# A change to a kernel

A Trainium2 kernel in raw Bass. Each change is traced through the code before it is run; then its result is given, and at the end why.

## The inputs

From the reference program:

~~~python
D_MODEL = 1024
BATCH = 1
SEQ = 512
DEPTH = 1
CHUNK = 64
POOL_GROUPS = 4
POOL_WINDOWS = (2, 4, 8, 16)
POOL_WIDTH = D_MODEL // 2
POOL_GROUP_DIM = POOL_WIDTH // POOL_GROUPS
SB_HEAD_DIM = 64
SB_HEADS = D_MODEL // 128
SB_WIDTH = SB_HEADS * SB_HEAD_DIM
SB_BLOCK = 128
MEM_LEN = 256
X_HEADS = 4
X_HEAD_DIM = D_MODEL // 16
X_WIDTH = X_HEADS * X_HEAD_DIM
N_BRANCHES = 3
D_FF = -(-8 * D_MODEL // (3 * 256)) * 256
RMS_EPS = 1e-6
IN_WIDTH = POOL_WIDTH + 3 * SB_WIDTH + X_WIDTH + N_BRANCHES * D_MODEL
DEPTH_2 = 2
N_MIXERS = 2
N_HGRN_LAYERS = (DEPTH_2 + 1) // 2
N_MLA_LAYERS = DEPTH_2 // 2
HGRN_EXPAND = 128
HGRN_HEADS = D_MODEL // HGRN_EXPAND
HGRN_VDIM = D_MODEL // HGRN_HEADS
HGRN_CHUNK = 64
MLA_HEADS = D_MODEL // 128
MLA_NOPE = 128
MLA_ROPE = 64
MLA_QK_HEAD = MLA_NOPE + MLA_ROPE
MLA_V_HEAD = 128
MLA_Q_LORA = D_MODEL // 4
MLA_KV_LORA = D_MODEL // 4
ROPE_THETA = 10000.0
Q_BLOCK = 128
D_FF_2 = 2816
FFN_CONV = 3
_drawn_inputs = setup_inputs
def setup_inputs(seed=0):
    out = dict(first_inputs(seed))
    for name, value in second_inputs(seed + 1).items():
        if name != "x":
            out[name + "_2"] = value
    return out
def setup_inputs(seed=0):
    import zlib
    import numpy as np
    out = dict(_drawn_inputs(seed))
    spreads = {}
    factors = {'pool_scale': 3.601,
     'norm_mem': 8.0,
     'norm_mix_post': 3.002,
     'norm_ffn_pre': 2.834,
     'norm_ffn_post': 4.221,
     'norm_mix_2': 5.392,
     'norm_ffn_2': 4.335,
     'hgrn_out_norm_2': 7.423,
     'mla_q_a_norm_2': 8.0,
     'mla_kv_a_norm_2': 8.0,
     'mla_q_norm_2': 8.0,
     'mla_k_norm_2': 8.0,
     'ffn_conv_b_2': 8.0}
    for name, (base, spread) in spreads.items():
        noise = np.random.default_rng([zlib.crc32(name.encode()), seed]).standard_normal(out[name].shape)
        drawn = base * np.exp(spread * noise) if base else spread * noise
        out[name] = __import__('jax').numpy.asarray(drawn.astype(out[name].dtype))
    for name, factor in factors.items():
        out[name] = (out[name] * factor).astype(out[name].dtype)
    return out
~~~

## The kernel

This version passes the check below. Parts that the changes do not touch are left out, as marked.

~~~python
from contextlib import ExitStack
import numpy as np
import concourse.bass as bass
from concourse import mybir
P = 128
S = 512
D = 1024
KD = D // P
M = 256
FF = 2816
NFF = FF // P
GROUPS = (12, NFF - 12)
EPS = 1e-6
NEG = -1.0e30
TB = S // P
TILE = S
# ... lines 17 to 24 left out
LEVELS = (64, 32, 16, 8, 4, 2, 1)
ZOFF = (0, 512, 1024, 896)
ZW = 1280
# ... lines 28 to 52 left out
    def mark(self, *event):
        self.n += 1
        assert self.table.setdefault(event, self.n) == self.n, event
        return self.sem, 1
    def at(self, *event):
        return self.sem, self.table[event] if self.counted else 0
class NoInstruction:
    def then_inc(self, sem, by):
        return self
# ... lines 62 to 71 left out
    def wait_ge(self, sem, value):
        if self.real and self.met.get(id(sem), 0) < value:
            self.met[id(sem)] = value
            self.op.wait_ge(sem, value)
# ... lines 76 to 79 left out
class Memory:
# ... lines 81 to 95 left out
        self.rstd = sb("rstd", TILE)
        self.rstd2 = self.big[:, 19 * TILE:20 * TILE]
        self.small = sb("small", 64)
        self.g_bank = ctx.enter_context(nc.psum_tensor("ps_gemm", [P, 4 * 512], F32))
        self.a_bank = ctx.enter_context(nc.psum_tensor("ps_attend", [P, 4 * 512], F32))
        self.T = Signal(sem("s_tensor_done"))
        self.A = Signal(sem("s_scalar_done"))
        self.V = Signal(sem("s_vector_done"))
# ... lines 104 to 117 left out
    def col(self, name, k=0, n=1):
        c = COL[name] + k
        return self.par[:, c:c + n]
    def gb(self, b, w=512, off=0):
        return self.g_bank[:, b * 512 + off:b * 512 + off + w]
    def ab(self, b, w=512, off=0):
        return self.a_bank[:, b * 512 + off:b * 512 + off + w]
    def bank(self, b, w=512):
# ... lines 126 to 152 left out
def unit_of(m, *event):
    return m.U.table[event] - 1
def high_to(m, s, u):
    while s.unit <= min(u, m.n_units - 1):
        high(m, s)
# ... lines 158 to 167 left out
        ins = t.op.matmul(out, m.wh[:, c:c + P], xl, start=False, stop=stop and n == len(pairs) - 1,
                          skip_group_check=True)
# ... lines 170 to 175 left out
        ins = products(m, t, out, base, pairs, start=q == 0, stop=q == 3)
# ... lines 177 to 189 left out
def pe_wide(m, t, kb, events, xh, xl, bank=None, half=()):
    bank = bank or m.gb
# ... lines 192 to 194 left out
        ins = products(m, t, tokens(bank(b), half), base, [(kb, tokens(xh[:, sl], half), tokens(xl[:, sl], half))],
                       start=kb == 0 and half != (1,), stop=kb == KD - 1)
# ... lines 197 to 203 left out
    s.op.activation(out, ps, ACT.Ln, bias=m.col("eps"), scale=1.0 / size).then_inc(*m.A.mark(*event, "ln"))
    s.wait_ge(*m.A.at(*event, "ln"))
    s.op.activation(out, out, ACT.Exp, scale=-0.5).then_inc(*m.A.mark(*event))
def pe_split_sum(m, t, event, out, ones, parts):
    for n, x in enumerate(parts):
        ins = t.op.matmul(out, ones, x, start=n == 0, stop=n == 1, skip_group_check=True)
    ins.then_inc(*m.T.mark(*event))
def act_operand(m, s, stage, j, src, hi, gain, width=TILE):
    s.op.activation(hi, src, ACT.Identity, scale=gain).then_inc(*m.A.mark(stage, "high", j))
    act_square(m, s, stage, j, src, width)
def act_square(m, s, stage, j, src, width=TILE):
# ... lines 215 to 224 left out
def dve_operand(m, v, stage, j, src, hi, lo, gain, width=TILE):
# ... lines 226 to 240 left out
def pe_norm_start(m, t, stage, events):
    if stage == "hgrn":
        t.wait_ge(*m.A.at("ffn0out", "rstd", 1))
    for kb, half in pieces(stage):
# ... lines 245 to 247 left out
        pe_wide(m, t, kb, events, m.nh, m.nl, half=half)
# ... lines 249 to 267 left out
def act_norm_start(m, s, stage, first):
    first = unit_of(m, *first)
    high_to(m, s, first + WIDE + (3 if stage == "ffn0" else 1))
    s.tables(LOGEXP)
    s.wait_ge(*m.T.at(stage, "total"))
    act_rstd(m, s, (stage, "rstd"), m.rstd[:, :], m.ab(3), D)
    if not stage.startswith("ffn"):
        high_to(m, s, first + 2 * WIDE - (stage == "hgrn"))
        s.ahead = True
def dve_scaled(m, v, dst, ps, scale=1.0):
    if scale == 1.0:
# ... lines 279 to 284 stand in the diff
    ins.then_inc(*m.T.mark(*event))
MEMORY_PARTS = ((0, 2), (2, 4), (4, 8))
def memory_part(j):
    return [a <= j < b for a, b in MEMORY_PARTS].index(True)
def memory_tiles(m, j):
    mem = m.big[:, 4 * TILE:8 * TILE]
# ... lines 291 to 296 stand in the diff
        for kb in range(KD):
            if j == 0:
                t.wait_ge(*m.V.at("first", "low"))
                if kb == KD // 2:
                    take_unit(m, t)
            _, hi, lo = memory_tiles(m, kb)
            t.wait_ge(*m.V.at("mem", "low", kb))
            ins = products(m, t, m.ab(j // 2, M, (j % 2) * M), base, [(kb, hi, lo)], start=kb == 0 and j % 2 == 0,
# ... lines 305 to 319 left out
def act_start(m, s):
    def highs(stage, tiles):
        for j in tiles:
            (src, hi, _), gain = start_tile(m, stage, j)
            s.wait_ge(*((m.s_x[j // 2], 16) if stage == "in" else (m.s_mem[memory_part(j)], 16)))
            s.op.activation(hi, src, ACT.Identity, scale=gain).then_inc(*m.A.mark(stage, "high", j))
# ... lines 326 to 333 left out
    for half in range(2):
        sl = slice(half * UNIT // 2, (half + 1) * UNIT // 2)
        ins = s.op.activation(m.wh[:, sl], m.raw[:, sl], ACT.Copy)
        if half == 0:
            ins.then_inc(*m.A.mark("first", "high"))
# ... lines 339 to 352 left out
def dve_start(m, v):
# ... lines 354 to 357 left out
    def weights(units):
        for u in units:
            sl = slice(u % SLOTS * UNIT, (u % SLOTS + 1) * UNIT)
            v.wait_ge(m.s_hi, u + 1)
            v.op.tensor_tensor(m.wl[:, sl], m.raw[:, sl], m.wh[:, sl].bitcast(F32), ALU.subtract).then_inc(m.s_lo, 1)
    def sums(stage, out):
        for j in range(1, KD):
            v.wait_ge(*m.A.at(stage, "square", j))
            if j > 1:
# ... lines 367 to 372 stand in the diff
    lows("mem", range(1))
    sl = slice(UNIT // 2, UNIT)
    v.wait_ge(m.s_hi, 1)
    v.op.tensor_tensor(m.wl[:, sl], m.raw[:, sl], m.wh[:, sl].bitcast(F32), ALU.subtract).then_inc(m.s_lo, 1)
# ... lines 377 to 384 left out
def dve_memory_values(m, v):
    v.wait_ge(*m.A.at("mem", "rstd"))
# ... lines 387 to 393 left out
def act_memory_values(m, s):
    s.wait_ge(*m.T.at("mem", "values"))
    s.op.activation(m.big[:, 4 * M:6 * M], m.ab(2), ACT.Copy).then_inc(*m.A.mark("mem", "values"))
# ... lines 397 to 400 left out
    src, dst = p, a
    for _ in range(g + 1):
        src, dst = dst, (b if dst is a else a)
    return p, a, b, src, dst
def pe_pool(m, t, g):
    bank = pool_bank(g)
    *_, src, _ = pool_tiles(m, g)
    t.wait_ge(*m.V.at("pool", "mixed", g))
    t.op.matmul(m.gb(bank), m.col("w_mix", g * P, P), src, start=True, stop=True).then_inc(*m.T.mark("pool", g))
# ... lines 410 to 413 left out
    s.op.activation(dst, m.gb(pool_bank(g)), ACT.Identity, scale=m.col("pool_scale", g))\
# ... lines 415 to 433 left out
    src, dst = p, a
# ... lines 435 to 441 left out
        src, dst = dst, (b if dst is a else a)
# ... lines 443 to 450 left out
def pe_cross(m, t):
    keys, vals, xq, prob, pt = cross_tiles(m)
    def tile(tb, half):
        bank = pool_bank(tb + 1)
# ... lines 455 to 460 left out
    def scores(tb):
# ... lines 462 to 472 left out
    for tb in range(TB):
# ... lines 474 to 515 left out
def act_cross(m, s):
    _, _, _, prob, pt = cross_tiles(m)
# ... lines 518 to 525 left out
    for tb in range(TB):
# ... lines 527 to 529 left out
        for h in range(4):
            ins = s.op.activation(prob[:, h * M:(h + 1) * M], m.a_bank[:, h * M:(h + 1) * M], ACT.Exp,
                                  bias=nb[:, h:h + 1], scale=0.125, accum_out=sm[:, h:h + 1])
# ... lines 533 to 572 left out
    for tb in range(TB):
# ... lines 574 to 609 left out
        ins = s.op.activation(stick_stacks(m, hh)[1][rows[0 if own else 1], :], q[rows[0], :], ACT.Copy)
# ... lines 611 to 616 left out
        ins = s.op.activation(stick_stacks(m, hh)[0][own, :], k[own, :], ACT.Copy)
# ... lines 618 to 633 left out
        ins = v.op.tensor_tensor(keys[other, :], k[own, :], keys[own, :].bitcast(F32), ALU.subtract)
# ... lines 635 to 656 left out
        ins = t.op.matmul(zb[:, ZOFF[kb]:ZOFF[kb] + P], ident, mask, start=False, stop=False, skip_group_check=True)
# ... lines 658 to 682 left out
    for half in range(2):
# ... lines 684 to 730 left out
    s.op.activation(x, x, ACT.Exp, scale=-1.0).then_inc(*m.A.mark("stick", "exp", i, hh))
    s.wait_ge(*m.A.at("stick", "exp", i, hh))
    s.op.activation(x, x, ACT.Ln, bias=m.col("one")).then_inc(*m.A.mark("stick", "ln", i, hh))
# ... lines 734 to 744 left out
def act_stick(m, s, i):
    vtok = stick_tiles(m)[3]
    keep = [m.rstd2, m.ss[:, :]]
    first = unit_of(m, "stick", "v", i) - 2
# ... lines 749 to 887 left out
def pe_project_mix(m, t):
    hi, lo = m.bigr[:, 0:8 * TILE], m.bigr[:, 8 * TILE:16 * TILE]
# ... lines 890 to 896 left out
    for half in range(2):
# ... lines 898 to 912 left out
def pe_half_total(m, t, stage, half):
    t.wait_ge(*m.V.at(stage, "sum", KD - 1, half))
    pe_sum_over_partitions(m, t, (stage, "total", half), half_total(m, stage, half), tokens(m.ss[:, :], (half,)))
# ... lines 916 to 928 left out
def act_project_mix(m, s):
    first = unit_of(m, "mixed", 0)
# ... lines 931 to 953 left out
    return m.bank(j) if stage == "hgrn" and j >= WIDE else m.big_tile(j)
def act_post_norm(m, s, before, stage, gain):
    late = fourth_unit(m, stage)
    for n, (j, half) in enumerate(pieces(stage)):
        src, hi, _ = residual_tile(m, j)
        s.wait_ge(*m.V.at(stage, "residual", j, *half))
        s.op.activation(tokens(hi, half), tokens(src, half), ACT.Identity, scale=m.col(gain, j))\
# ... lines 961 to 983 left out
def dve_last_branch(m, v, post_gain):
    j, h, f = KD - 1, residual_tile(m, KD - 1)[0], m.big_tile(KD - 1)
    for half in ((0,), (1,)):
        v.op.scalar_tensor_tensor(out=tokens(f, half), in0=last_mixed(m, *half), scalar=m.col(post_gain, j),
                                  in1=tokens(m.rstd2, half), op0=ALU.mult, op1=ALU.mult)\
            .then_inc(*m.V.mark("ffn0", "branch", j, *half))
    v.wait_ge(*m.V.at("ffn0", "branch", j, 1))
    v.op.tensor_tensor(h, h, f, ALU.add).then_inc(*m.V.mark("ffn0", "residual", j))
def dve_post_norm(m, v, before, stage, post_gain, gain):
    todo = pieces(stage)
    def low(j, half):
        if stage == "hgrn" and j >= GPSIMD_LOWS:
            return
        src, hi, lo = (tokens(x, half) for x in residual_tile(m, j))
        v.wait_ge(*m.A.at(*piece_event(stage, "high", j, half)))
        v.op.scalar_tensor_tensor(out=lo, in0=src, scalar=m.col(gain, j), in1=hi.bitcast(F32), op0=ALU.mult,
                                  op1=ALU.subtract).then_inc(*m.V.mark(*piece_event(stage, "low", j, half)))
    if stage == "ffn0":
        low(*todo[0])
    for n, (j, half) in enumerate(todo):
# ... lines 1004 to 1012 left out
    if stage == "ffn0":
        dve_unit_low(m, v, fourth_unit(m, stage))
    if stage == "hgrn":
        for j in range(1, VECTOR_SUMS + 1):
# ... lines 1017 to 1019 left out
            v.op.tensor_tensor(m.ss[:, :], m.ss[:, :], square_place(m, j), ALU.add).then_inc(*m.V.mark(stage, "sum", j))
    else:
        for j in range(1, KD):
            dve_square_sum(m, v, stage, j)
# ... lines 1024 to 1030 stand in the diff
    v.wait_ge(m.s_lo, u)
    v.op.tensor_tensor(m.wl[:, sl], m.raw[:, sl], m.wh[:, sl].bitcast(F32), ALU.subtract).then_inc(m.s_lo, 1)
def ffn_first(n, g, idx, half):
# ... lines 1034 to 1044 left out
def pe_down_bank_free(m, t, n, g, b):
# ... lines 1046 to 1050 left out
    elif g:
        t.wait_ge(*m.A.at(stage, "kept", 0, b))
    else:
        t.wait_ge(*m.A.at(stage, "rstd"))
# ... lines 1055 to 1113 left out
def act_ffn(m, s, n):
# ... lines 1115 to 1119 left out
    for g, count in enumerate(GROUPS):
        s.tables(SILU)
        for idx in range(count):
            for half in range(2):
                y, c = ffn_y(m, n, idx, half), 22 * half + tile0 + idx
                s.wait_ge(*m.V.at(stage, "scaled", g, idx, half))
                if n:
# ... lines 1127 to 1130 left out
                    s.op.activation(y, m.sq_tile(half), ACT.Identity, bias=m.col(f"conv_b{n - 1}", c),
                                    scale=m.col(f"conv_w{n - 1}", 88 + c)).then_inc(*m.A.mark(stage, "tap2", g, idx, half))
# ... lines 1133 to 1148 left out
        for j in range(KD):
            if n == 0 and g == 0:
                s.wait_ge(*ffn_out(m, stage, g, j))
                s.op.activation(m.big_tile(j), m.bank(j), ACT.Copy).then_inc(*m.A.mark(stage, "kept", g, j))
# ... lines 1153 to 1161 left out
            elif n == 1 and g:
                h, hi, _ = residual_tile(m, j)
# ... lines 1164 to 1167 left out
        for half in range(2):
            act_half_rstd(m, s, "ffn0out", half)
def dve_ffn(m, v, n):
# ... lines 1171 to 1175 left out
    for g, count in enumerate(GROUPS):
        for idx in range(count):
# ... lines 1178 to 1180 left out
            for half in range(2):
# ... lines 1182 to 1185 left out
                if n:
# ... lines 1187 to 1191 left out
                    v.op.scalar_tensor_tensor(out=y[:, 2:S], in0=u[:, 0:S - 2], scalar=w(0), in1=y[:, 2:S], op0=ALU.mult,
                                              op1=ALU.add).then_inc(*m.V.mark(stage, "tap0", g, idx, half))
# ... lines 1194 to 1196 left out
            hi, lo = ffn_operand(m, idx)
            v.wait_ge(*m.A.at(stage, "high", g, idx))
            v.op.tensor_tensor(lo, x, hi.bitcast(F32), ALU.subtract).then_inc(*m.V.mark(stage, "low", g, idx))
        if n == 1 and g == 0:
            dve_rope(m, v)
        for j in range(KD):
            f, (h, _, _) = m.big_tile(j), residual_tile(m, j)
            if n == 0 and g:
                out = branch_tile(m, "hgrn", j)
                v.wait_ge(*ffn_out(m, stage, g, j))
                v.wait_ge(*m.A.at(stage, "kept", 0, KD - 1))
                if j < KD - 1:
                    v.op.tensor_tensor(out, f, m.bank(j), ALU.add).then_inc(*m.V.mark(stage, "kept", g, j))
# ... lines 1210 to 1215 left out
            elif n:
# ... lines 1217 to 1219 left out
                v.op.tensor_tensor(h, h, m.bank(j), ALU.add).then_inc(*m.V.mark(stage, "residual", g, j))
        tile0 += count
def dve_last_kept(m, v):
    f, ps = m.big_tile(KD - 1), m.bank(KD - 1)
    for half in range(2):
        out = tokens(ps, (half,))
        v.op.tensor_tensor(out, tokens(f, (half,)), out, ALU.add).then_inc(*m.V.mark("ffn0", "kept", 1, KD - 1, half))
        if half == 0:
            dve_square_sum(m, v, "ffn0out", KD - 2)
            dve_half_sum(m, v, "ffn0out", 0)
# ... lines 1230 to 1237 stand in the diff
    v.op.tensor_tensor(h, h, ps, ALU.add).then_inc(*m.V.mark(stage, "residual", j))
    for k in ((j - 1,) if j < KD - 1 else (j - 1, j)):
        if k >= 0:
            src, hi, lo = residual_tile(m, k)
            dve_operand(m, v, stage, k, src, hi, lo, m.col(gain, k))
def pe_fourth_tile(m, t, stage, tile, quarters):
# ... lines 1244 to 1246 left out
    ins = products(m, t, m.gb(3), base, pairs, start=not begun, stop=begun)
    if begun:
        ins.then_inc(*m.U.mark(stage, "projected", WIDE))
# ... lines 1250 to 1253 left out
        pe_tile(m, t, (stage, "projected", j), m.gb(j % 4), *rest)
    for j in (4, 5, 6):
        t.wait_ge(*m.V.at(stage, "residual", j))
def act_project_out(m, s, stage, gain):
    first = unit_of(m, stage, "projected", 0)
    for j in range(KD):
        high_to(m, s, first + max(j + 3, 4))
        h, hi, _ = residual_tile(m, j)
# ... lines 1262 to 1266 left out
def dve_raw_bounds(m, v):
    raw = m.col("hgrn_lb", 0, 8)
    v.op.tensor_tensor(m.small[:, 24:32], raw, raw, ALU.subtract).then_inc(*m.V.mark("bounds", "raw"))
# ... lines 1270 to 1312 left out
def pe_attend(m, t, i):
    x = Head(m, i)
    bank = out_bank(m, i)
# ... lines 1316 to 1324 left out
        ins = t.op.matmul(bank[:, (c + 1) * P:(c + 1) * P + b - a], x.vtok[:, c * P:(c + 1) * P], x.cross[:, a:b], start=False,
                          stop=c == 2, skip_group_check=True)
# ... lines 1327 to 1329 left out
def pe_finish(m, t, i):
    hi, lo, ones = head_squares(m)
# ... lines 1332 to 1367 left out
    for kk, qq, out, first in ((kb[:, 0:P], qf[:, P:2 * P], 0, 1), (x.k0, qf[:, 2 * P:3 * P], 128, 0),
                               (x.k0, x.q3, 256, 0), (kb[:, P:2 * P], qf[:, 2 * P:3 * P], 384, 0),
                               (kb[:, P:2 * P], x.q3, 512, 1), (kb[:, 2 * P:3 * P], qf[:, 3 * P:4 * P], 640, 0)):
        ins = t.op.matmul(m.ab(1, P, out), kk, qq, start=bool(first), stop=False, skip_group_check=True)
    ins.then_inc(*m.T.mark("hgrn", "cross", i))
def pe_head(m, t, i):
# ... lines 1374 to 1378 left out
        pe_tile(m, t, ("hgrn", "f", i + 1), f_bank(m, i + 1), m.nh, m.nl)
    def q_tile(quarters):
        t.wait_ge(*(m.A.at("hgrn", "o", i - 1) if i else m.V.at("hgrn", "q", 0)))
        pe_tile(m, t, ("hgrn", "q", i + 1), m.gb(1), m.nh, m.nl, quarters)
# ... lines 1383 to 1385 left out
        pe_tile(m, t, ("hgrn", "g", i), m.gb(3), m.nh, m.nl, quarters)
    def v_tile(quarters):
        t.wait_ge(*m.A.at("hgrn", "vtok", i))
        pe_tile(m, t, ("hgrn", "v", i + 1), m.gb(2), m.nh, m.nl, quarters)
# ... lines 1390 to 1430 left out
    for n in range(4, len(LEVELS)):
# ... lines 1432 to 1434 left out
                pe_project_step(m, t, n - 1)
        elif i:
# ... lines 1437 to 1442 stand in the diff
        t.wait_ge(*m.A.at("hgrn", "o", KD - 2))
        t.wait_ge(*m.A.at("hgrn", "vtok", KD - 1))
    pe_wide(m, t, kb, [("ffn1", "projected", j) for j in range(WIDE)], m.bigr[:, 0:8 * TILE], m.bigr[:, 8 * TILE:16 * TILE])
# ... lines 1446 to 1458 left out
def act_attend(m, s, i):
# ... lines 1460 to 1465 left out
    s.op.activation(x.o, out_bank(m, i), ACT.Copy).then_inc(*m.A.mark("hgrn", "o", i))
    if i < KD - 1:
        s.wait_ge(*m.A.at("hgrn", "head_square", i))
        s.op.activation(head_squares(m)[0], m.ss[:, :], ACT.Copy).then_inc(*m.A.mark("hgrn", "square_high", i))
# ... lines 1470 to 1475 left out
def act_high_out(m, s, i):
    s.wait_ge(*m.V.at("hgrn", "gated", i))
    s.op.activation(m.high_tile(i), Head(m).o, ACT.Copy).then_inc(*m.A.mark("hgrn", "high_out", i))
# ... lines 1479 to 1486 left out
    s.op.activation(tmp, tmp, ACT.Exp, scale=-1.0).then_inc(*m.A.mark("hgrn", "f_exp", i))
    s.wait_ge(*m.A.at("hgrn", "f_exp", i))
    s.op.activation(tmp, tmp, ACT.Ln, bias=m.col("one")).then_inc(*m.A.mark("hgrn", "f_ln", i))
    s.wait_ge(*m.A.at("hgrn", "f_ln", i))
    s.op.activation(tmp, tmp, ACT.Exp, scale=-1.0).then_inc(*m.A.mark("hgrn", "f", i))
# ... lines 1492 to 1499 left out
    s.op.activation(tile, tile, ACT.Silu).then_inc(*m.A.mark("hgrn", what, i))
# ... lines 1501 to 1563 left out
    before = level_before(i, n, 4)
# ... lines 1565 to 1567 left out
    v.op.tensor_tensor(x1, g1, mid, ALU.subtract).then_inc(*m.V.mark("hgrn", "distances", i, n))
# ... lines 1569 to 1574 left out
    v.op.tensor_tensor(xs, xs, left_and_right(x.pair, w), ALU.mult).then_inc(*m.V.mark("hgrn", "factors", i, n))
# ... lines 1576 to 1594 left out
    v.op.tensor_scalar(x.key, x.tmp, -1.0, 1.0, ALU.mult, ALU.add).then_inc(*m.V.mark("hgrn", "key", i))
    v.op.tensor_scalar(x.tmp, x.tmp, 2.0 ** -63, None, ALU.max).then_inc(*m.V.mark("hgrn", "forget", i))
# ... lines 1597 to 1633 left out
    v.op.tensor_tensor(x.o, x.o, x.sg, ALU.mult).then_inc(*m.V.mark("hgrn", "gated", i))
# ... lines 1635 to 1641 left out
    v.op.tensor_tensor(x.qf, x.qs, x.eg, ALU.mult).then_inc(*m.V.mark("hgrn", "qf", i))
    v.wait_ge(*m.A.at("hgrn", "to_end", i))
    v.op.tensor_tensor(x.kb, x.kb, x.key, ALU.mult).then_inc(*m.V.mark("hgrn", "decayed", i))
# ... lines 1645 to 1648 left out
def dve_head_square_low(m, v, i):
    hi, lo, _ = head_squares(m)
# ... lines 1651 to 1653 left out
    v.op.tensor_tensor(lo, m.ss[:, :], hi.bitcast(F32), ALU.subtract).then_inc(*m.V.mark("hgrn", "square_low", i))
# ... lines 1655 to 1731 left out
def dve_rope(m, v):
# ... lines 1733 to 1747 left out
    v.op.tensor_scalar(k, k, magic, None, ALU.subtract).then_inc(*m.V.mark("rope", "reduced", 0))
# ... lines 1749 to 1757 left out
    v.op.tensor_scalar(cos, cos, -2.0, 1.0, ALU.mult, ALU.add).then_inc(*m.V.mark("rope"))
MLA_SIZE = 192
R64 = slice(0, 64)
SOFF = (896, 1024, 512, 0)
class Latent:
    def __init__(self, m, h=0):
        t = m.big_tile
        self.kr, self.krsq, self.krot = t(0), t(1), t(2)
        self.qrr, self.kn, self.krn = t(5 + h % 2), t(7), t(9)
        parts = lambda k: (m.nh[:, k * TILE:(k + 1) * TILE], m.nl[:, k * TILE:(k + 1) * TILE])
        self.q_parts, self.k_parts, self.kr_parts = parts(1 + h % 2), parts(5), parts(6)
# ... lines 1769 to 1774 stand in the diff
        self.squares = [t(5), t(6), t(3), t(4)]
        self.values = [m.rstd2, m.rstd[:, :], t(8), t(10), t(0), t(17), m.sq_tile(1), m.col("scan_keep", 0, S)]
        self.probs = [m.big[:, 12 * TILE + o:12 * TILE + o + w] for o, w in ((0, 128), (128, 256), (384, 384), (768, 512))]
        self.pt = m.big[:, 12 * TILE + ZW:12 * TILE + 2 * ZW]
        self.ident, self.mask = m.nl[:, 0:P], m.nl[:, P:2 * P]
        self.high = lambda k: m.high_tile(k)
        self.low = lambda k: m.high_tile(4 + k)
R128 = slice(64, 128)
# ... lines 1783 to 1794 left out
def act_latent_rstd(m, s, j, out, bank):
    s.wait_ge(*m.T.at("mla", "total_in", j))
    s.op.activation(out, m.ab(bank), ACT.Ln, bias=m.col("eps2"), scale=1.0 / 256).then_inc(*m.A.mark("mla", "ln_in", j))
    s.wait_ge(*m.A.at("mla", "ln_in", j))
    s.op.activation(out, out, ACT.Exp, scale=-0.5).then_inc(*m.A.mark("mla", "rstd_in", j))
def act_latent(m, s):
    x = Latent(m)
    first = unit_of(m, "mla", "in", 0)
# ... lines 1803 to 1807 left out
    def parts(j):
        s.wait_ge(*m.V.at("mla", "normed_in", j))
        s.op.activation(x.high(j), x.latent[j], ACT.Copy).then_inc(*m.A.mark("mla", "high_in", j))
# ... lines 1811 to 1829 left out
def dve_latent(m, v):
# ... lines 1831 to 1862 left out
    v.wait_ge(*m.A.at("mla", "rstd"))
# ... lines 1864 to 1873 left out
def act_key_rope(m, s):
    x = Latent(m)
    s.wait_ge(*m.T.at("mla", "key_rope"))
    s.op.activation(x.krot, m.gb(3), ACT.Copy).then_inc(*m.A.mark("mla", "key_rope"))
# ... lines 1878 to 1880 left out
def pe_front(m, t, h):
    x = Latent(m)
# ... lines 1883 to 1888 stand in the diff
        else:
            t.wait_ge(*m.V.at("mla", "normed_in", FRONT_BANK[name]))
# ... lines 1891 to 1894 left out
def act_front(m, s, h):
    x = Latent(m, h)
    for name in front_order(h):
        s.wait_ge(*m.U.at("mla", "front", name, h))
        if name == "k":
            if h:
                s.wait_ge(*m.T.at("mla", "total_k", h - 1))
            s.op.activation(x.sqk, m.gb(2), ACT.Square).then_inc(*m.A.mark("mla", "square_k", h))
        elif name == "q":
# ... lines 1904 to 1949 stand in the diff
    x = Latent(m, h)
    s.wait_ge(*m.T.at("mla", "total_k", h))
    s.wait_ge(*(m.V.at("mla", "k_rope", h - 1) if h else m.V.at("mla", "normed_in", 3)))
    act_rstd(m, s, ("mla", "rstd_k", h), x.rk, m.gb(3), MLA_SIZE)
# ... lines 1954 to 1960 stand in the diff
    x = Latent(m, h)
    v.wait_ge(*m.A.at("mla", "rstd_k", h))
    v.op.scalar_tensor_tensor(out=x.kn, in0=m.gb(2), scalar=m.col("g_k", 0), in1=x.rk, op0=ALU.mult, op1=ALU.mult)\
# ... lines 1964 to 1966 left out
    v.op.tensor_tensor(x.krn, x.krot, x.rk, ALU.mult).then_inc(*m.V.mark("mla", "k_rope", h))
def act_rotary_high(m, s, h):
    x = Latent(m, h)
    s.wait_ge(*m.V.at("mla", "r_sum", h))
    if h > 1:
        s.wait_ge(*m.T.at("mla", "scores", h - 2, 1))
    s.op.activation(x.r_stack[R64, :], x.qrr[R64, :], ACT.Copy).then_inc(*m.A.mark("mla", "r_high", h))
def dve_rotary_low(m, v, h):
    x = Latent(m, h)
    v.wait_ge(*m.A.at("mla", "r_high", h))
    v.op.tensor_tensor(x.r_stack[R128, :], x.qrr[R64, :], x.r_stack[R64, :].bitcast(F32), ALU.subtract)\
        .then_inc(*m.V.mark("mla", "r_low", h))
def act_key_high(m, s, h):
    x = Latent(m, h)
    if h:
        s.wait_ge(*m.T.at("mla", "scores", h - 1, 1))
    s.wait_ge(*m.V.at("mla", "normed", h))
# ... lines 1984 to 1994 stand in the diff
    for tb in blocks:
        bank = m.ab(tb)
        if half:
            t.wait_ge(*m.A.at("mla", "values", half - 1, tb))
# ... lines 1999 to 2002 left out
        else:
            t.wait_ge(*m.A.at("mla", "rstd"))
        t.wait_ge(*m.V.at("mla", "low_in", 3))
        for kb in range(2):
            c = base + kb * 4 * P
            hi, lo = (part(2 + kb)[:, tb * P:(tb + 1) * P] for part in (x.high, x.low))
# ... lines 2009 to 2011 left out
        ins.then_inc(*(m.U if tb == TB - 1 else m.T).mark("mla", "values", half, tb))
    if TB - 1 in blocks:
        t.unit += 1
def act_values(m, s, half, blocks):
    x = Latent(m)
    for tb in blocks:
        s.wait_ge(*(m.U if tb == TB - 1 else m.T).at("mla", "values", half, tb))
        s.op.activation(x.values[4 * half + tb], m.ab(tb), ACT.Copy)\
            .then_inc(*m.A.mark("mla", "values", half, tb))
def pe_scores(m, t, h):
    x = Latent(m, h)
# ... lines 2023 to 2029 stand in the diff
    for qb in (3, 2, 0, 1):
        n = (qb + 1) * P
# ... lines 2032 to 2037 stand in the diff
        t.op.matmul(out, q_lo[:, qb * P:n], k_hi[:, 0:n], start=False, stop=False, skip_group_check=True)
        for keys in x.kr_parts:
            t.op.matmul(out, x.r_stack[:, qb * P:n], keys[:, 0:n], start=False, stop=False, skip_group_check=True)
        ins = t.op.matmul(m.ab(0, P, SOFF[qb] + qb * P), x.ident, x.mask, start=False, stop=True, skip_group_check=True)
        if qb != 2:
            ins.then_inc(*m.T.mark("mla", "scores", h, qb))
def act_softmax(m, s, h):
    x = Latent(m, h)
    nb, sm = m.small[:, 4:8], m.small[:, 8:12]
    for qb in (3, 2, 0, 1):
        s.wait_ge(*m.V.at("mla", "bias", h, 0 if qb == 2 else qb))
        if h:
            s.wait_ge(*m.T.at("mla", "probs", h - 1))
        s.op.activation(x.probs[qb], m.ab(0, (qb + 1) * P, SOFF[qb]), ACT.Exp, bias=nb[:, qb:qb + 1],
                        scale=x.rq[:, qb:qb + 1], accum_out=sm[:, qb:qb + 1]).then_inc(*m.A.mark("mla", "exp", h, qb))
def dve_maxima(m, v, h):
    x = Latent(m, h)
    mx, nb = (m.small[:, o:o + TB] for o in (0, 4))
    v.wait_ge(*m.A.at("mla", "rq", h))
    for qb in (3, 2, 0, 1):
        v.wait_ge(*m.T.at("mla", "scores", h, 0 if qb == 2 else qb))
        v.op.tensor_reduce(mx[:, qb:qb + 1], m.ab(0, (qb + 1) * P, SOFF[qb]), AX_X, ALU.max)\
            .then_inc(*m.V.mark("mla", "max", h, qb))
        v.wait_ge(*m.V.at("mla", "max", h, qb))
        v.op.scalar_tensor_tensor(out=nb[:, qb:qb + 1], in0=mx[:, qb:qb + 1], scalar=-1.0, in1=x.rq[:, qb:qb + 1],
                                  op0=ALU.mult, op1=ALU.mult).then_inc(*m.V.mark("mla", "bias", h, qb))
# ... lines 2064 to 2072 left out
def pe_probs(m, t, h):
    x = Latent(m)
    t.wait_ge(*m.V.at("mla", "probs", h))
    for qb in range(TB):
        for kb in range(qb + 1):
            ins = t.op.transpose(m.ab(0, P, ZOFF[kb] + (qb - kb) * P), x.probs[qb][:, kb * P:(kb + 1) * P],
                                 m.col("ident", 0, P))
    ins.then_inc(*m.T.mark("mla", "probs", h))
def act_probs(m, s, h):
    x = Latent(m)
# ... lines 2083 to 2089 stand in the diff
    t.wait_ge(*(m.V.at("mla", "kept", h - 1) if h else m.A.at("mla", "values", 1, TB - 1)))
    for kb in range(TB):
        w = S - kb * P
        ins = t.op.matmul(m.ab(3, w, kb * P), x.values[4 * (h // 4) + kb][:, h % 4 * P:(h % 4 + 1) * P], x.pt[:, ZOFF[kb]:ZOFF[kb] + w],
                          start=kb == 0, stop=kb == 3, skip_group_check=True)
    ins.then_inc(*m.T.mark("mla", "out", h))
def act_keep(m, s, h):
    s.wait_ge(*m.T.at("mla", "out", h))
    s.op.activation(m.high_tile(8 + h), m.ab(3), ACT.Copy).then_inc(*m.A.mark("mla", "kept", h))
def dve_keep(m, v, h):
    v.wait_ge(*m.A.at("mla", "kept", h))
    v.op.tensor_tensor(m.high_tile(16 + h), m.ab(3), m.high_tile(8 + h).bitcast(F32), ALU.subtract)\
        .then_inc(*m.V.mark("mla", "kept", h))
def pe_latent_step(m, t, kb):
    t.wait_ge(*m.V.at("mla", "kept", kb))
    if kb == 0:
        t.wait_ge(*m.A.at("mla", "rq", KD - 1))
        t.wait_ge(*m.V.at("mla", "normed", KD - 1))
    pe_wide(m, t, kb, [("ffn2", "projected", j) for j in range(WIDE)], m.bigr[:, 8 * TILE:16 * TILE],
            m.bigr[:, 16 * TILE:24 * TILE])
def pe_heads(m, t):
    pe_front(m, t, 0)
# ... lines 2112 to 2141 left out
def act_heads(m, s):
# ... lines 2143 to 2157 left out
    projected = unit_of(m, "ffn2", "projected", 0)
    for h in range(KD):
        if h + 2 < KD:
            high_to(m, s, unit_of(m, "mla", "front", "r", h + 2))
        act_softmax(m, s, h)
        if h:
            act_keep(m, s, h - 1)
        else:
# ... lines 2166 to 2173 stand in the diff
            act_front(m, s, h + 2)
        if h == KD - 3:
            high_to(m, s, projected + 1)
        act_probs(m, s, h)
        if h == KD - 3:
            high_to(m, s, projected + 2)
        if h + 2 < KD:
            act_stats(m, s, h + 2)
            act_rotary_high(m, s, h + 2)
    act_keep(m, s, KD - 1)
# ... lines 2184 to 2194 stand in the diff
        if h < KD - 1:
            dve_keys(m, v, h + 1)
        dve_softmax(m, v, h)
        if h:
# ... lines 2199 to 2207 stand in the diff
    pe_memory(m, t)
    pe_norm_start(m, t, "in", [("cross", "q", 0), ("cross", "q", 1), ("pool", 0)])
# ... lines 2210 to 2257 left out
def gpsimd_lows(m, g, stage):
    for j in range(GPSIMD_LOWS, KD):
        _, hi, lo = residual_tile(m, j)
        g.wait_ge(*m.A.at(stage, "scaled", j))
        g.op.tensor_tensor(lo, scaled_tile(m, j), hi.bitcast(F32), ALU.subtract).then_inc(*m.G.mark(stage, "low", j))
def gpsimd_program(m, g):
    by_vector = units_by_vector(m)
    g.wait_ge(m.s_lo, START_UNITS)
    for u in range(START_UNITS, m.n_units):
# ... lines 2267 to 2269 left out
        if u == fourth_unit(m, "hgrn"):
            gpsimd_lows(m, g, "hgrn")
        j, w = u % SLOTS, UNIT_S if short_unit(m, u) else UNIT
        a, b = slice(j * UNIT, j * UNIT + w // 2), slice(j * UNIT + w // 2, j * UNIT + w)
# ... lines 2274 to 2280 stand in the diff
        j, w = u % SLOTS, UNIT_S if short_unit(m, u) else UNIT
        short, k = unit_source(m, u)
# ... lines 2283 to 2299 left out
    for j in range(KD):
        sl = slice(j * TILE, (j + 1) * TILE)
        q.wait_ge(*m.V.at("ffn2", "residual", 1, j))
        q.op.dma_start(m.dram_out[:, sl], m.h[:, sl]).then_inc(m.s_out, 16)
    q.wait_ge(m.s_out, 16 * KD)
def weight_units(w):
# ... lines 2306 to 2351 left out
    values = kv.reshape(-1, KD, 2, P)[:, :, 1].reshape(-1, D)
# ... lines 2353 to 2361 left out
def parameters(w):
# ... lines 2363 to 2388 left out
    levels = [(r // (2 * w) == c // (2 * w)) & (r // w % 2 == 0) & (c // w % 2 == 1) for w in LEVELS]
# ... lines 2390 to 2458 left out
~~~

## The check

Each version is built for the chip and then run in the instruction-level simulator with its race detector on. The run must end, and the outputs must be finite and agree with the reference within bounds. A version can fail by a data race, a semaphore race, a deadlock, NaN or inf, wrong values, a read of memory that it has not written, or a refusal by the build. The simulator fills memory that was never written with NaN and refuses most reads of bytes that still belong to an earlier tile. The race detector takes semaphore waits and drains, with what follows from them, as order. Queue order serves between TensorE's matmuls and transposes, except in the row-tile case below; on another engine it does not order a compute instruction's write after an earlier compute instruction's read, whatever the distance. It also counts as data races, when nothing orders them, two engines on one PSUM bank and 32-partition quadrant, reads included; two matmuls from different row tiles of one tiling mode into one bank and quadrant; and two Pool instructions in which different Q7 cores both read or both write the same 16 partitions, the cores being counted from each operand's start partition. A wait on an engine's compute instruction covers its earlier compute instructions. Most reads of SBUF or PSUM bytes last written under another tensor's name are refused, padding included.

## Change 1, to the kernel above

~~~diff
--- before.py
+++ after.py
@@ -279,6 +279,13 @@
         return v.op.tensor_tensor(dst, ps, m.rstd[:, 0:dst.shape[1]], ALU.mult)
     return v.op.scalar_tensor_tensor(out=dst, in0=ps, scalar=scale, in1=m.rstd[:, 0:dst.shape[1]], op0=ALU.mult,
                                      op1=ALU.mult)
+def pe_keep_busy(m, t, bank, widths):
+    for w in widths:
+        t.op.matmul(bank[:, 0:w], m.col("ones", 0, P), m.col("levels", 0, w), start=True, stop=True)
+def pe_first_busy(m, t):
+    t.wait_ge(*m.V.at("first", "zeros"))
+    for w in (512, 512, 512, 256):
+        t.op.matmul(m.gb(3, w), m.rstd[:, 0:P], m.rstd[:, 0:w], start=True, stop=True)
 def pe_to_tokens(m, t, event, bank, src, blocks):
     for b in range(blocks):
         ins = t.op.transpose(bank[:, b * P:(b + 1) * P], src[:, b * P:(b + 1) * P], m.col("ident", 0, P))
@@ -291,6 +298,7 @@
     sl, lo = slice(j * M, (j + 1) * M), slice((KD + j) * M, (KD + j + 1) * M)
     return mem[:, sl], m.bigr[:, sl], m.bigr[:, lo]
 def pe_memory(m, t):
+    pe_first_busy(m, t)
     t.wait_ge(m.s_gains, 16)
     for j in range(4):
         base = take_unit(m, t) if j else 0
@@ -367,6 +375,7 @@
                 v.wait_ge(*m.V.at(stage, "sum", j - 1))
             v.op.tensor_tensor(out, out if j > 1 else start_square(m, stage, 0), start_square(m, stage, j), ALU.add)\
                 .then_inc(*m.V.mark(stage, "sum", j))
+    v.op.memset(m.rstd[:, :], 0.0).then_inc(*m.V.mark("first", "zeros"))
     sl = slice(0, UNIT // 2)
     v.wait_ge(*m.A.at("first", "high"))
     v.op.tensor_tensor(m.wl[:, sl], m.raw[:, sl], m.wh[:, sl].bitcast(F32), ALU.subtract).then_inc(*m.V.mark("first", "low"))
@@ -1024,7 +1033,8 @@
 def fourth_unit(m, stage):
     return unit_of(m, *(("ffn0", "up", 0, 0, 0) if stage == "ffn0" else ("hgrn", "f", 0))) + WIDE
 def units_by_vector(m):
-    return fourth_unit(m, "ffn0"), fourth_unit(m, "hgrn") - 1, unit_of(m, "mla", "values", 1, TB - 1)
+    return (fourth_unit(m, "ffn0"), fourth_unit(m, "hgrn") - 1, unit_of(m, "mla", "values", 1, TB - 1),
+            unit_of(m, "ffn2", "projected", 1))
 def dve_unit_low(m, v, u):
     sl = slice(u % SLOTS * UNIT, (u % SLOTS + 1) * UNIT)
     v.wait_ge(m.s_hi, u + 1)
@@ -1230,8 +1240,12 @@
     dve_half_sum(m, v, "ffn0out", 1)
     dve_unit_low(m, v, fourth_unit(m, "hgrn") - 1)
 def pe_post_ffn(m, t):
-    for half in range(2):
-        pe_half_total(m, t, "ffn0out", half)
+    t.wait_ge(*m.V.at("ffn0", "kept", 1, 1))
+    pe_keep_busy(m, t, m.gb(1), (512, 256))
+    pe_half_total(m, t, "ffn0out", 0)
+    pe_keep_busy(m, t, m.gb(1), (128,))
+    pe_half_total(m, t, "ffn0out", 1)
+    pe_keep_busy(m, t, m.gb(1), (512, 512, 256))
 def dve_residual(m, v, stage, j, ps, out, gain):
     h, _, _ = residual_tile(m, j)
     v.wait_ge(*out)
@@ -1437,6 +1451,8 @@
             v_tile((0, 1) if n == 4 else (n - 3,))
         elif n < 6:
             v_tile((n - 2,))
+        if i == 0 and n in (4, 6):
+            pe_keep_busy(m, t, m.gb(0), (512, 512) if n == 4 else (512, 512, 512))
 def pe_project_step(m, t, kb):
     t.wait_ge(*m.V.at("hgrn", "low_out", kb))
     if kb == 0:
@@ -1769,6 +1785,7 @@
         self.r_stack = m.nh[:, (3 + h % 2) * TILE:(4 + h % 2) * TILE]
         self.rk, self.stack, self.table = t(11), t(17), t(18)
         self.rq = m.small[:, 52 + 4 * (h % 2):56 + 4 * (h % 2)]
+        self.total_q = m.gb(0, TB) if h < 2 else m.ab(0, TB, ZW)
         self.factor_q, self.factor_kv = m.rstd2, t(11)
         self.sqq, self.sqk, self.sqr = m.ss[:, :], m.sq_tile(0), self.krsq
         self.latent = [t(12 + k) for k in range(4)]
@@ -1883,6 +1900,8 @@
     for name in front_order(h):
         base = take_unit(m, t)
         blk0 = 2 if name == "k" else 0
+        if h and name == "q":
+            t.wait_ge(*m.V.at("mla", "q_low", h - 1))
         if h:
             t.wait_ge(*{"q": m.A.at("mla", "rq", h - 1), "r": m.V.at("mla", "rotated", h - 1),
                         "k": m.V.at("mla", "normed", h - 1)}[name])
@@ -1904,46 +1923,48 @@
             if h:
                 s.wait_ge(*m.T.at("mla", "total_q", h - 1))
             s.op.activation(x.sqq, m.gb(0), ACT.Square).then_inc(*m.A.mark("mla", "square_q", h))
-            if h > 1:
-                s.wait_ge(*m.T.at("mla", "scores", h - 2, 1))
-            s.op.activation(x.q_parts[0], m.gb(0), ACT.Identity, scale=m.col("g_q", 0)).then_inc(*m.A.mark("mla", "q", h))
         else:
             if h:
                 s.wait_ge(*m.V.at("mla", "sum_q", h - 1))
             s.op.activation(x.sqr[R128, :], m.gb(1)[R128, :], ACT.Square).then_inc(*m.A.mark("mla", "square_r", h))
+    if h > 1:
+        s.wait_ge(*m.T.at("mla", "scores", h - 2, 1))
+    s.op.activation(x.q_parts[0], m.gb(0), ACT.Identity, scale=m.col("g_q", 0)).then_inc(*m.A.mark("mla", "q", h))
+def dve_sum_k(m, v, h):
+    x = Latent(m, h)
+    v.wait_ge(*m.A.at("mla", "square_k", h))
+    v.wait_ge(*m.A.at("mla", "square_kr"))
+    v.op.tensor_tensor(x.sqk[R64, :], x.sqk[R64, :], x.krsq[R64, :], ALU.add).then_inc(*m.V.mark("mla", "sum_k", h))
+def dve_sum_q(m, v, h):
+    x = Latent(m, h)
+    v.wait_ge(*m.A.at("mla", "square_r", h))
+    v.wait_ge(*m.A.at("mla", "square_q", h))
+    v.op.tensor_tensor(x.sqq[R128, :], x.sqq[R128, :], x.sqr[R128, :], ALU.add).then_inc(*m.V.mark("mla", "sum_q", h))
 def dve_front(m, v, h):
     x = Latent(m, h)
-    def sum_k():
-        v.wait_ge(*m.A.at("mla", "square_k", h))
-        v.wait_ge(*m.A.at("mla", "square_kr"))
-        v.op.tensor_tensor(x.sqk[R64, :], x.sqk[R64, :], x.krsq[R64, :], ALU.add).then_inc(*m.V.mark("mla", "sum_k", h))
-    if h:
-        sum_k()
     hi, lo = x.q_parts
     v.wait_ge(*m.A.at("mla", "q", h))
     v.op.scalar_tensor_tensor(out=lo, in0=m.gb(0), scalar=m.col("g_q", 0), in1=hi.bitcast(F32), op0=ALU.mult,
                               op1=ALU.subtract).then_inc(*m.V.mark("mla", "q_low", h))
-    v.wait_ge(*m.A.at("mla", "square_r", h))
-    v.wait_ge(*m.A.at("mla", "square_q", h))
-    v.op.tensor_tensor(x.sqq[R128, :], x.sqq[R128, :], x.sqr[R128, :], ALU.add).then_inc(*m.V.mark("mla", "sum_q", h))
     if h == 0:
         v.wait_ge(*m.V.at("rope"))
     v.op.scalar_tensor_tensor(out=x.qrr, in0=m.gb(1), scalar=m.col("g_q", 1), in1=x.table, op0=ALU.mult, op1=ALU.mult)\
         .then_inc(*m.V.mark("mla", "rotated", h))
     v.wait_ge(*m.V.at("mla", "rotated", h))
     v.op.tensor_tensor(x.qrr[R64, :], x.qrr[R64, :], x.qrr[R128, :], ALU.add).then_inc(*m.V.mark("mla", "r_sum", h))
-    if h == 0:
-        sum_k()
 def pe_stats(m, t, h):
     x = Latent(m)
     t.wait_ge(*m.V.at("mla", "sum_k", h))
     t.wait_ge(*(m.A.at("mla", "rstd_k", h - 1) if h else m.A.at("mla", "key_rope")))
     pe_sum_over_partitions(m, t, ("mla", "total_k", h), m.gb(3), x.sqk)
     t.wait_ge(*m.V.at("mla", "sum_q", h))
-    t.wait_ge(*m.V.at("mla", "q_low", h))
+    if h < 2:
+        t.wait_ge(*m.V.at("mla", "q_low", h))
+    else:
+        t.wait_ge(*m.A.at("mla", "rq", h - 1))
     for tb in range(TB):
         for o in range(0, P, 32):
-            ins = t.op.matmul(m.gb(0, 1, tb)[o:o + 32, :], x.sqq[:, tb * P + o:tb * P + o + 32], m.col("ones"), start=tb == 0,
+            ins = t.op.matmul(x.total_q[o:o + 32, tb:tb + 1], x.sqq[:, tb * P + o:tb * P + o + 32], m.col("ones"), start=tb == 0,
                               stop=tb == TB - 1, skip_group_check=True)
     ins.then_inc(*m.T.mark("mla", "total_q", h))
 def act_stats(m, s, h):
@@ -1954,7 +1975,7 @@
     s.wait_ge(*m.T.at("mla", "total_q", h))
     if h > 1:
         s.wait_ge(*m.A.at("mla", "exp", h - 2, 1))
-    s.op.activation(x.rq, m.gb(0, TB), ACT.Ln, bias=m.col("eps192")).then_inc(*m.A.mark("mla", "ln_q", h))
+    s.op.activation(x.rq, x.total_q, ACT.Ln, bias=m.col("eps192")).then_inc(*m.A.mark("mla", "ln_q", h))
     s.wait_ge(*m.A.at("mla", "ln_q", h))
     s.op.activation(x.rq, x.rq, ACT.Exp, scale=-0.5).then_inc(*m.A.mark("mla", "rq", h))
 def dve_keys(m, v, h):
@@ -1984,11 +2005,11 @@
     s.op.activation(x.k_parts[0], x.kn, ACT.Copy).then_inc(*m.A.mark("mla", "k_high", h, 0))
     s.wait_ge(*m.V.at("mla", "k_rope", h))
     s.op.activation(x.kr_parts[0], x.krn, ACT.Copy).then_inc(*m.A.mark("mla", "k_high", h, 1))
-def dve_key_low(m, v, h):
+def dve_key_low(m, v, h, n):
     x = Latent(m, h)
-    for n, (src, (hi, lo)) in enumerate(((x.kn, x.k_parts), (x.krn, x.kr_parts))):
-        v.wait_ge(*m.A.at("mla", "k_high", h, n))
-        v.op.tensor_tensor(lo, src, hi.bitcast(F32), ALU.subtract).then_inc(*m.V.mark("mla", "k_low", h, n))
+    src, (hi, lo) = ((x.kn, x.k_parts), (x.krn, x.kr_parts))[n]
+    v.wait_ge(*m.A.at("mla", "k_high", h, n))
+    v.op.tensor_tensor(lo, src, hi.bitcast(F32), ALU.subtract).then_inc(*m.V.mark("mla", "k_low", h, n))
 def pe_values(m, t, half, blocks):
     x = Latent(m)
     base = take_unit(m, t)
@@ -2023,7 +2044,7 @@
     t.wait_ge(*m.V.at("mla", "k_low", h, 1))
     t.wait_ge(*m.V.at("mla", "r_low", h))
     if h:
-        t.wait_ge(*m.A.at("mla", "pt", h - 1))
+        t.wait_ge(*m.A.at("mla", "pt_first", h - 1))
     else:
         t.wait_ge(*m.A.at("mla", "values", 1, 1))
         t.wait_ge(*m.A.at("mla", "matrices"))
@@ -2032,6 +2053,8 @@
         out = m.ab(0, n, SOFF[qb])
         if h == 0 and qb == 1:
             t.wait_ge(*m.A.at("mla", "values", 1, TB - 2))
+        if h and qb == 2:
+            t.wait_ge(*m.A.at("mla", "pt", h - 1))
         (q_hi, q_lo), (k_hi, k_lo) = x.q_parts, x.k_parts
         t.op.matmul(out, q_hi[:, qb * P:n], k_hi[:, 0:n], start=qb != 0, stop=False, skip_group_check=True)
         t.op.matmul(out, q_hi[:, qb * P:n], k_lo[:, 0:n], start=False, stop=False, skip_group_check=True)
@@ -2083,7 +2106,8 @@
     s.wait_ge(*m.T.at("mla", "probs", h))
     if h:
         s.wait_ge(*m.T.at("mla", "out", h - 1))
-    s.op.activation(x.pt, m.ab(0, ZW), ACT.Copy).then_inc(*m.A.mark("mla", "pt", h))
+    s.op.activation(x.pt[:, 0:512], m.ab(0, 512), ACT.Copy).then_inc(*m.A.mark("mla", "pt_first", h))
+    s.op.activation(x.pt[:, 512:ZW], m.ab(0, ZW - 512, 512), ACT.Copy).then_inc(*m.A.mark("mla", "pt", h))
 def pe_out(m, t, h):
     x = Latent(m)
     t.wait_ge(*m.A.at("mla", "pt", h))
@@ -2166,8 +2190,6 @@
             act_values(m, s, 1, (3,))
         if h < KD - 1:
             act_key_high(m, s, h + 1)
-        if h == KD - 3:
-            high_to(m, s, projected)
         if h == KD - 1:
             high_to(m, s, projected + 3)
         if h + 2 < KD:
@@ -2184,11 +2206,16 @@
     high_to(m, s, unit_of(m, "ffn2", "projected", 2) + 3)
     act_project_out(m, s, "ffn2", "g_ffn2_1")
 def dve_heads(m, v):
+    dve_sum_q(m, v, 0)
     dve_front(m, v, 0)
+    dve_sum_k(m, v, 0)
     dve_keys(m, v, 0)
     dve_rotary_low(m, v, 0)
-    dve_key_low(m, v, 0)
+    dve_key_low(m, v, 0, 0)
+    dve_key_low(m, v, 0, 1)
     dve_unit_low(m, v, unit_of(m, "mla", "values", 1, TB - 1))
+    dve_sum_k(m, v, 1)
+    dve_sum_q(m, v, 1)
     dve_front(m, v, 1)
     for h in range(KD):
         dve_maxima(m, v, h)
@@ -2199,9 +2226,18 @@
             dve_keep(m, v, h - 1)
         if h < KD - 1:
             dve_rotary_low(m, v, h + 1)
-            dve_key_low(m, v, h + 1)
+        if h + 2 < KD:
+            dve_sum_k(m, v, h + 2)
+        if h < KD - 1:
+            dve_key_low(m, v, h + 1, 0)
+        if h + 2 < KD:
+            dve_sum_q(m, v, h + 2)
+        if h < KD - 1:
+            dve_key_low(m, v, h + 1, 1)
         if h + 2 < KD:
             dve_front(m, v, h + 2)
+        if h == KD - 3:
+            dve_unit_low(m, v, unit_of(m, "ffn2", "projected", 1))
     dve_keep(m, v, KD - 1)
     dve_project_out(m, v, "ffn2", "g_ffn2_1")
 def tensor_program(m, t):
@@ -2274,7 +2310,7 @@
         g.wait_ge(m.s_hi, u + 1)
         g.op.tensor_tensor(m.wl[:, a], m.raw[:, a], m.wh[:, a].bitcast(F32), ALU.subtract)
         g.op.tensor_tensor(m.wl[:, b], m.raw[:, b], m.wh[:, b].bitcast(F32), ALU.subtract).then_inc(m.s_lo, 1)
-INPUT_BEHIND = {3: (0,), 6: (1,), 7: (2,), 8: (3,)}
+INPUT_BEHIND = {3: (0,), 4: (1,), 7: (2,), 8: (3,)}
 def sync_program(m, q):
     q.op.dma_start(m.par[:, 0:FIRST_COLS], m.dram_par[:, 0:FIRST_COLS]).then_inc(m.s_gains, 16)
     for u in range(m.n_units):
~~~

### Trace

1. Hunks in diff order.
- `pe_keep_busy` and `pe_first_busy`: dummy matmuls. The second writes `m.gb(3)` from `m.rstd`.
- `pe_memory` calls `pe_first_busy`. `dve_start` adds a memset of `m.rstd` that marks ("first","zeros").
- `units_by_vector` gains the unit of ("ffn2","projected",1).
- `pe_post_ffn`: dummy matmuls into `m.gb(1)` around the two half totals.
- HGRN level loop: dummy matmuls into `m.gb(0)` for i == 0, n in (4, 6).
- `Latent.total_q`: `m.gb(0, TB)` for h < 2, else `m.ab(0, TB, ZW)`.
- `pe_front`: a wait on `q_low` of h-1 for "q".
- `act_front`: the gained copy to `q_parts[0]` moves to the end. The DVE sums are split out. `pe_stats` swaps its `q_low` wait for `rq` h-1 when h >= 2.
- `act_stats`: Ln reads `x.total_q`.
- `dve_key_low`: takes a part number.
- `pe_scores`: starts after `pt_first`, and waits for `pt` only at qb == 2. `act_probs`: the copy is split at column 512.
- `act_heads`: one `high_to` removed. `dve_heads`: reordered, plus `dve_unit_low`.
- `INPUT_BEHIND`: key 6 becomes 4.

2. First busy matmuls. Who writes `m.rstd` before the read? `v.op.memset(m.rstd[:, :], 0.0)` marks "zeros" and PE waits for it. The four matmuls read columns 0:128 and 0:512, both inside the 512-wide tile. ACT later overwrites `m.rstd` in `act_norm_start`, after `s.wait_ge(*m.T.at(stage, "total"))`. A wait on that PE instruction covers the earlier matmuls. The memset is ordered through PE as well. Closed.

3. `pe_post_ffn` waits for ("ffn0","kept",1,1), which DVE marks after reading `m.bank(1)`. The body of `bank` is left out. If `bank(1)` is `gb(1)`, its last printed reader is covered. Where `half_total` lies is also left out. The `gb(0)` dummies in the HGRN loop depend on `f_bank` and on `pe_head`, both partly left out. No finding rests on these.

4. The extra vector unit. Let u be the unit of projected 1. `dve_unit_low` waits for `s_hi` u+1 and `s_lo` u. ACT runs `high_to(m, s, projected + 1)` in trip h = KD-3 = 5, before `act_probs`, and `high_to` works while `s.unit <= u`. DVE asks for it at the end of trip 5. The removed `high_to(projected)` is subsumed by the later call. No cycle shows in the printed lines.

5. Split of the pt copy. `pt_first` reads columns 0:512, bank 0. `pt` reads 512:1280, banks 1 and 2. Scores in order (3, 2, 0, 1) write columns 0:512, then 512:896, 896:1024 and 1024:1280. qb 3 touches only bank 0, after `pt_first`. qb 2 waits for `pt`. `pe_out` reads `x.pt` after `pt`, and ACT is past both copies then. Closed for the copies themselves.

6. The q operand. `q_parts[0]` is written at the end of `act_front`, after `scores` h-2, and `dve_front` waits for ("mla","q",h). The next front's "q" writes `gb(0)` after `q_low` h-1, so the low-part read of bank 0 is protected. For h = 2 it also waits for `rq` 1, whose Ln read `gb(0)`. Closed.

7. The new place of `total_q`. `m.ab(0, TB, ZW)` is columns 1280:1284 of `ps_attend`, and 1280 // 512 = 2, so it lies in bank 2 (1024:1536) at offset 256. The same bank holds qb 1 of the scores (1024:1280) and the transposes for kb = 2 (ZOFF 1024). Byte ranges are disjoint, but the Trainium skill's PSUM page says that a different address in the same bank and quadrant still collides. The 32-row outputs cover all four quadrants.

8. Engine orders for a middle trip, h = 2, with stats for head 4. ACT per trip runs `act_softmax(2)`, `act_keep(1)`, `act_key_high(3)`, `act_front(4)`, `act_probs(2)`, `act_stats(4)`, `act_rotary_high(4)`. So the Ln that reads bank 2, `s.op.activation(x.rq, x.total_q, ACT.Ln, ...)`, comes after `pt` 2 and before `act_softmax(3)`. DVE per trip runs maxima(2), keys(3), softmax(2), keep(1), rotary_low(3), sum_k(4), key_low(3,0), sum_q(4), key_low(3,1), front(4).

9. Question: does anything hold PE's next write of bank 2 until that Ln has read? The write is `pe_scores(3)`, qb 1. Its waits are `k_low` 3 part 1, `r_low` 3, `pt_first` 2, and `pt` 2 at qb 2.
- `pt` 2 is the ACT instruction before `act_stats(4)`, so it does not cover the Ln.
- `k_low` 3 and `r_low` 3 are DVE instructions of trip 2. What they follow on ACT, `k_high` 3, `square_k` 4, `square_q` 4, `square_r` 4 and `rotary_high` 3 among it, all comes before `act_probs(2)` on ACT.
Nothing printed in `pe_scores` waits for `rq` 4 or `ln_q` 4.

10. Could the order of `pe_heads`, which is left out, close it? Three placements of `pe_stats(4)` need testing.
- Before `pe_probs(2)`: the total is ordered after the exps of head 2 through `square_q` 4. The Ln and the qb 1 write of scores 3 stay unordered, as in step 9.
- Between `pe_probs(2)` and `pe_scores(3)`: the waits of `pe_stats(4)` are `sum_k` 4, `rstd_k` 3, `sum_q` 4 and `rq` 3, all available before the `pt` 2 copy. PE may then write bank 2 while ACT copies columns 512:1280 of it, besides the step 9 pair.
- After `pe_scores(3)`: the DVE maximum of qb 1 waits only for `scores` 3,1 and `rq` 3, and reads 1024:1280. The total write follows on PE with no wait for that read, so PE and DVE meet in bank 2.
Placing it after `pe_probs(3)` would deadlock, since `act_stats(4)` precedes `act_softmax(3)`.

11. Could the whole `pe_front(5)` stand before `pe_scores(3)` and bring in its `rq` 4 wait? Its "k" part waits for `normed` 4, done in `dve_keys(4)` in DVE trip 3 after `dve_maxima(3)`, which needs `scores` 3. That would be a cycle, so it must come later. Only an explicit extra wait in the untouched left-out lines could help. The former place, `gb(0)`, needed none there, because the next "q" front waited for `rq`.

12. Does the accumulation survive? `start=tb == 0` clears bank 2 bits per quadrant. The scores' first matmul at qb 1 has its own `start`, so a complete score group is not broken by a total before or after it. The values would likely be right; the ordering is the defect.

13. Weighing. The busy matmuls, the pt split and the vector unit close or stay quiet on the printed lines. The shared bank 2 leaves an unordered pair for every workable place of `pe_stats`, first met with head 2's total in trip 0: Ln of head 2 against scores of head 1, qb 1. The residual doubt is an unseen wait in `pe_heads`. The forecast is a PSUM bank conflict, reported as a data race.

Verdict before the run: it fails with a data race (chance of passing: 23 in 100).

### Result

The version failed with a data race.

~~~text
PsumBankConflict: PSUM bank conflict (core 0): PE WRITE(ps_gemm) and the earlier DVE READ(ps_gemm) both use PSUM bank 0, partitions 0-31, and nothing orders them: the earlier instruction is DVE instruction #1148 and engine PE is only synchronized with DVE instructions through #1146.
Prior Instruction I-6628 : DVE TensorScalarPtr wait:S[s_scalar_done]>=648 out=[dt.float32r@normed_low_set+512:[[4096, 128], [1, 512]]] in=[dt.float32@ps_gemm_set:[[2048, 128], [1, 512]], dt.float32@parameters_set+346:[[3392, 128], [1, 1]], dt.float32@normed_high_set+512:[[4096, 128], [1, 512]]] op0=AluOpType.mult reverse0=False op1=AluOpType.subtract reverse1=False apply_transpose=False is_tensor_scalar_addr=False is_scalar_tensor_tensor=True is_tensor_tensor_scan=False negate_second_output=False  update:S[s_vector_done]++1
Current Instruction I-15644 :  PE Matmult wait:S[s_vector_done]>=971 out=[dt.float32@ps_gemm_set:[[2048, 32], [1, 1]]] in=[dt.float32@parameters_set+17:[[3392, 128], [1, 1]], dt.float32@sum_of_squares_set:[[512, 128], [1, 32]]] start_tensor_calc=True stop_tensor_calc=False tile_size=(128, 32) tile_position=(0, 0) 
~~~

## Trying a fix

The matmul reads `sum_of_squares` and writes `ps_gemm` column 0: it is the total in `pe_stats`. The DVE read is `dve_front`'s low part at an even head's offset 512. The change makes `total_q` depend on the head, but `pe_stats` keeps `x = Latent(m)`, so head 2 still writes `gb(0)`, without the `q_low` wait. DVE trip 0 runs `sum_q` 2, `k_low` 1,1, `q_low` 2: #1146, #1147, #1148. PE knows #1146 only, so this total also precedes `pe_scores(1)`.

Passing `h` alone would expose the bank 2 conflict of step 9. `ab(3)` serves better: `sum_q` h follows both `kept` reads of head h-3, and `values` 1,3 for head 2. A repair must then hold `pe_out(h-2)` until Ln of head h has read.

~~~diff
--- before.py
+++ after.py
@@ -1786,5 +1786,5 @@
         self.rk, self.stack, self.table = t(11), t(17), t(18)
         self.rq = m.small[:, 52 + 4 * (h % 2):56 + 4 * (h % 2)]
-        self.total_q = m.gb(0, TB) if h < 2 else m.ab(0, TB, ZW)
+        self.total_q = m.gb(0, TB) if h < 2 else m.ab(3, TB)
         self.factor_q, self.factor_kv = m.rstd2, t(11)
         self.sqq, self.sqk, self.sqr = m.ss[:, :], m.sq_tile(0), self.krsq
@@ -1954,5 +1954,5 @@
     v.op.tensor_tensor(x.qrr[R64, :], x.qrr[R64, :], x.qrr[R128, :], ALU.add).then_inc(*m.V.mark("mla", "r_sum", h))
 def pe_stats(m, t, h):
-    x = Latent(m)
+    x = Latent(m, h)
     t.wait_ge(*m.V.at("mla", "sum_k", h))
     t.wait_ge(*(m.A.at("mla", "rstd_k", h - 1) if h else m.A.at("mla", "key_rope")))
@@ -2111,4 +2111,6 @@
 def pe_out(m, t, h):
     x = Latent(m)
+    if h + 2 < KD:
+        t.wait_ge(*m.A.at("mla", "ln_q", h + 2))
     t.wait_ge(*m.A.at("mla", "pt", h))
     t.wait_ge(*(m.V.at("mla", "kept", h - 1) if h else m.A.at("mla", "values", 1, TB - 1)))
~~~

Writer and Ln now name the same place, away from `q_low`'s bank and from scores and transposes. `pe_out` overwrites `ab(3)` only after Ln has read it. The risk is the left-out `pe_heads`: if `pe_out(h)` stood before `pe_stats(h+2)`, the new wait would deadlock. Starting scores after `pt_first` suggests that `pe_out` likely follows them, and the message puts the totals before the scores. Later trips and the extra DVE unit may still hide another fault. Chance of passing: 72 in 100.

The patched version failed with a data race.

~~~text
RaceCondition: Serialization hazard (Vector (DVE) instruction with SBUF inputs in different quadrants then Vector (DVE) read through the second SBUF read interface): the earlier instruction is DVE instruction #1270 and engine DVE is only synchronized with DVE instructions through #1269 when the current instruction issues; the earlier instruction's two SBUF tensor inputs start in different quadrants (groups of 32 partitions), the current one has two SBUF tensor inputs or may run in a two-port perf mode (trn2: and reads a quadrant of the earlier one's second input), and the engine does not wait until it is empty before any instruction after the earlier one, the current one included: it can hang.
Earlier instruction:
[cut]
~~~

### A second try, on top of the first

The first fault is gone: the run passes the totals and stops at another fault which it hid. The message is cut before its instructions, so their identity is counted. The DVE instruction with SBUF inputs in different quadrants is `r_sum`, `qrr[R64]` plus `qrr[R128]`; its second input covers partitions 64 to 127. `r_sum` 2 was #1150, two after `q_low` 2. With likely 24 instructions a trip (the softmax is left out), #1270 is `r_sum` 7 in trip 5. There the change puts `dve_unit_low` directly behind `dve_front(h + 2)`. Its subtraction reads `raw` and `wh` on all partitions, and waits only for `s_hi` and `s_lo`. In other trips `dve_maxima` follows, with waits on later DVE instructions. The repair must wait for `r_sum` 7 before that call.

~~~diff
--- before.py
+++ after.py
@@ -2240,4 +2240,5 @@
             dve_front(m, v, h + 2)
         if h == KD - 3:
+            v.wait_ge(*m.V.at("mla", "r_sum", h + 2))
             dve_unit_low(m, v, unit_of(m, "ffn2", "projected", 1))
     dve_keep(m, v, KD - 1)
~~~

The wait is for the completion of `r_sum` 7, so it is finished before the subtraction reads its second input, and the hazard needs no wait between the two. DVE issued `r_sum` 7 just before, so the wait adds no cycle. The extra unit keeps its place. What remains is what this stop hid: the last heads, the order on `s_lo` around the new DVE unit, and the output projection. Their left-out lines weigh little against a pass. Chance of passing: 83 in 100.

The patched version passed the check.

The run confirms both cures in the simulator; the patched version was not run on a chip. The order of `pe_out` and `pe_stats` was a guess at left-out lines, and so was the count of 24. `pe_out(h)` now follows the Ln of head h+2 where that head exists, and DVE's new unit waits out `r_sum` 7. The second message was cut, so its two instructions were inferred; that this one wait cleared it bears them out. `dve_sum_k(0)` also follows an `r_sum`, but reads partitions 0 to 63 only and needs no wait.

## Why change 1 failed

The first rule is the check's, shared by the Trainium skill's PSUM page: two engines on one bank and quadrant need order. The former unconditional `q_low` wait gave it. On a chip such a pair raises PSUM_COLLISION where the two meet in time, and the totals can replace q columns 0:4 before they are read. Moreover `act_stats` passes `h`, so its Ln read a place where no total was written.

The second rule is on the skill's VectorE page: behind an instruction whose SBUF inputs start in different quadrants, another that shares a quadrant through the second read interface can hang unless a wait on the first, a drain or a held instruction comes after the first, up to and including the second. The unit's waits on `s_hi` and `s_lo` are not waits on `r_sum` 7. Before the change `dve_maxima(6)` followed `r_sum` 7.

The trace in hindsight. The outcome was reached by a wrong cause. Steps 7, 9 and 10 decided it, on bank 2 of `ps_attend`; PE writes bank 0 of `ps_gemm`.
Step 6, "the low-part read of bank 0 is protected": only against the next front, not against head 2's total.
Step 7 gives bank 2 as the place of the total: that is true of the Ln's read, but `pe_stats` builds `Latent(m)`, so its outputs are in `gb(0)`.
Step 10, "PE and DVE meet in bank 2" and "PE may then write bank 2 while ACT copies columns 512:1280 of it": no total write goes there.
Step 12, "The values would likely be right": Ln reads 1280:1284, which no total wrote. Its "clears bank 2 bits per quadrant" is false too: the bits cleared are those of `gb(0)`.
Step 13, "first met with head 2's total": through the wrong pair. Its "the vector unit close or stay quiet on the printed lines" is false too: step 4 checked the unit's semaphores and not the instruction in front of it.
Step 9's Ln read against `pe_scores` does stand in the printed lines, not run; the patched version moves the totals to bank 3 and makes `pe_out` wait for `ln_q`. Steps 3 and 10 rested on left-out lines.

To carry over. When a buffer's place becomes dependent on `h`, check at every user whether the object is built with `h` or with its default, before judging the waits around the new place. When a Vector instruction is moved or added, look also for earlier ones with two SBUF inputs in different quadrants, and check that a wait on them, a drain or a held instruction comes in time, or that the two share no quadrant through the second read interface. If the moved instruction is itself such a one, check those that follow it.
